# A change to a kernel

A Trainium2 kernel in raw Bass. Each change is traced through the code before it is run; then its result is given, and at the end why.

## The inputs

From the reference program:

~~~python
D_MODEL = 1024
BATCH = 1
SEQ = 256
DEPTH = 2
N_MIXERS = 4
N_META = 16
Q_BLOCK = 128
EPS = 1e-6
POOL_WINDOWS = (2, 4, 8, 16)
N_POOL_GROUPS = len(POOL_WINDOWS)
POOL_GROUP = D_MODEL // N_POOL_GROUPS
N_HEADS = 16
HEAD_DIM = D_MODEL // N_HEADS
MLA_HEADS = 16
MLA_Q_RANK = 384
MLA_KV_RANK = 256
MLA_NOPE = 64
MLA_ROPE = 32
MLA_V = 64
ROPE_THETA = 10000.0
D_FF = ((-(-8 * D_MODEL // 3) + 255) // 256) * 256
DEPTH_2 = 1
GRID_W = 64
CTX_LEN = 256
HEAD_DIM_2 = 64
NA_HEADS = 8
NA_WIDTH = NA_HEADS * HEAD_DIM_2
NA_WIN_H = 8
NA_WIN_W = 16
HY_WIDTH = D_MODEL // 2
HY_ORDER = 2
HY_SHORT = 3
HY_EMB = 33
HY_BANDS = (HY_EMB - 1) // 2
HY_FFN = 64
HY_FAST_DECAY = 0.3
HY_SLOW_DECAY = 1.5
HY_TARGET = 1e-2
HY_FILTER_SCALE = 0.008
HY_PROJ = (HY_ORDER + 1) * HY_WIDTH
FFN_HIDDEN = -(-(8 * D_MODEL) // (3 * 256)) * 256
N_MOD = 6
RMS_EPS = 1e-6
NEG_INF = -1e30
IN_WIDTH = 3 * NA_WIDTH + HY_PROJ + 2 * D_MODEL
_drawn_inputs = setup_inputs
def setup_inputs(seed=0):
    out = dict(first_inputs(seed))
    for name, value in second_inputs(seed + 1).items():
        if name != "x":
            out[name + "_2"] = value
    return out
def setup_inputs(seed=0):
    import zlib
    import numpy as np
    out = dict(_drawn_inputs(seed))
    spreads = {}
    factors = {'norm_mix': 2.685,
     'norm_ffn': 3.273,
     'pool_scale': 3.194,
     'final_norm': 2.719,
     'norm1_g_2': 8.0,
     'norm2_g_2': 31.6,
     'na_rpb_2': 64.0,
     'hy_conv_b_2': 8.0,
     'hy_sin_freq_2': 8.0,
     'final_g_2': 7.871}
    for name, (base, spread) in spreads.items():
        noise = np.random.default_rng([zlib.crc32(name.encode()), seed]).standard_normal(out[name].shape)
        drawn = base * np.exp(spread * noise) if base else spread * noise
        out[name] = __import__('jax').numpy.asarray(drawn.astype(out[name].dtype))
    for name, factor in factors.items():
        out[name] = (out[name] * factor).astype(out[name].dtype)
    return out
~~~

## The kernel

This version passes the check below. Parts that the changes do not touch are left out, as marked.

~~~python
from contextlib import ExitStack
import numpy as np
import concourse.bass as bass
from concourse import mybir
ACT = mybir.ActivationFunctionType
ALU = mybir.AluOpType
F32 = mybir.dt.float32
F32R = mybir.dt.float32r
BF16 = mybir.dt.bfloat16
LNEXP, SILU, EXPT = "natural_log_exp_and_others", "silu_and_others", "exp_and_others"
WARM = 20
LINES, STILL, MOVING, UNDER = 8, 2, 1, 0
# ... lines 13 to 15 left out
        self.sem, self.n, self.at = sem, 0, {}
# ... lines 17 to 19 left out
    def then_inc(self, signal, *moments, by=1):
        signal.n += by
        for m in moments:
            if self.inst is None:
                assert m not in signal.at, m
                signal.at[m] = signal.n
            assert signal.at[m] == signal.n, m
        if self.inst is not None:
            self.inst.then_inc(signal.sem, by)
class Engine:
    def __init__(self, e=None):
        self.e, self.seen, self.loaded = e, {}, None
        self.next_half, self.over, self.spent = 0, set(), 0
    def wait_ge(self, signal, moment):
        if self.e is None:
            return
        value = signal.at[moment]
        if self.seen.get(id(signal), 0) < value:
            self.e.wait_ge(signal.sem, value)
            self.seen[id(signal)] = value
# ... lines 40 to 44 left out
    def act(self, out, src, func, **kw):
        return Issued(self.e and self.e.activation(out, src, func, **kw))
    def tt(self, out, a, b, op):
        return Issued(self.e and self.e.tensor_tensor(out, a, b, op))
    def stt(self, out, in0, scalar, in1, op0, op1):
        return Issued(self.e and self.e.scalar_tensor_tensor(out=out, in0=in0, scalar=scalar, in1=in1, op0=op0, op1=op1))
    def ts(self, out, src, s1, s2, op0, op1=None):
        if op1 is None:
            return Issued(self.e and self.e.tensor_scalar(out, src, s1, s2, op0=op0))
        return Issued(self.e and self.e.tensor_scalar(out, src, s1, s2, op0=op0, op1=op1))
# ... lines 55 to 62 left out
    def mm(self, out, stat, mov, start, stop):
        return Issued(self.e and self.e.matmul(out, stat, mov, start=start, stop=stop))
    def tr(self, out, src, ident):
        return Issued(self.e and self.e.transpose(out, src, ident))
# ... lines 67 to 109 left out
class Stream:
# ... lines 111 to 154 left out
    def spent(self, name):
        return (self.base[name] + self.tiles[name]) // 8
    def slots(self):
        first, last = self.half_of(("gate", 0)), self.half_of(("out", 0))
        order = list(range(6))
        self.slot, self.before, holds = {}, {}, {}
# ... lines 161 to 190 left out
class Kernel:
# ... lines 192 to 194 left out
        self.S = {n: Signal(self.ctx.enter_context(nc.semaphore(n))) for n in SIGNALS}
        self.W = Stream()
# ... lines 197 to 199 left out
    def at(self, name, off, cols, dt=F32, parts=128):
        self.names += 1
        self.off[name] = off
        return self.nc.alloc_sbuf_tensor_at(f"{name}_{self.names}", [parts, cols], dt, offset=self.sb0 + off)
# ... lines 204 to 214 left out
    def line(self, off, r):
        a = (self.sb0 + off + 63) // 64
        return 64 * (a + (r - a) % LINES) - self.sb0
# ... lines 218 to 228 left out
        self.ident = self.cst[:, NCOLS:NCOLS + 128]
# ... lines 230 to 232 left out
        self.r0_off = o
# ... lines 234 to 237 left out
        self.small = put("small", 128)
# ... lines 239 to 251 left out
        self.ps = [self.ctx.enter_context(nc.psum_tensor(f"ps{i}", [128, 512], F32)) for i in range(8)]
# ... lines 253 to 308 left out
        before = self.W.raw_before[x]
# ... lines 310 to 344 left out
        src, load = self.source(use)
# ... lines 346 to 352 left out
    def casts(self, A, spent, most=None):
        W = self.W
# ... lines 355 to 361 left out
    def rest(self, E, use, signal):
        src, load = self.source(use)
        s = self.W.slot[use]
        E.wait_ge(self.S["w_hi"], use)
        E.tt(self.wl[s][:, :], src, self.wh[s][:, :].bitcast(F32), ALU.subtract).then_inc(signal, use)
    def rests(self, V, spent, late=False, most=None):
        W = self.W
        if late:
            V.spent, spent = spent, V.spent
        V.spent = max(V.spent, spent)
        end = W.halves if most is None else min(W.halves, V.next_half + most)
        while V.next_half < end:
            b = W.before[("half", V.next_half)]
            if b is not None and not (b[1] < spent if b[0] == "half" else b in V.over):
                break
            h = V.next_half
            if not self.on_pool(h):
                self.rest(V, ("half", h), self.S["w_lo"])
            V.next_half += 1
    def project(self, P, name, out, xh, xl, tile, lo=0, hi=None, wide=False):
        W = self.W
# ... lines 383 to 404 left out
    def memory_sb(self):
# ... lines 406 to 413 left out
        self.sk_ = [[area(f"k{n}{i}", T1, F32R, line=MOVING) for n in "hl"] for i in range(2)]
# ... lines 415 to 421 left out
        at = self.area(self.w0 + 12 * T1, self.w1)
        self.as_ = [at(f"a{i}", T1) for i in range(4)]
    def memory_context(self):
        put = self.area(self.line(self.w1, MOVING), self.w_tail)
        self.ada.append(self.cb[:, 1024:2048])
        self.CH, self.CL = put("ch", 2048, F32R), put("cl", 2048, F32R)
        self.ada += [self.at(f"ada{2 + i}", self.line(self.w1, MOVING) + 4096 * i, 1024)[:, :] for i in range(3)]
# ... lines 429 to 437 left out
    def memory_second(self):
# ... lines 439 to 443 left out
        w = self.area(self.w0 + 12 * T1, self.w1)
        self.rope, self.tmp = w("rope", 640), [w(f"tmp{i}", 256) for i in range(4)]
        w = self.area(self.w1, self.sb_end)
        nat = lambda i: (w(f"nath{i}", 512, F32R, line=UNDER), w(f"natl{i}", 512, F32R))
        self.nat = [nat(0), nat(1)]
        self.QQ = [tuple(w(f"nq{n}{i}", 256, F32R, line=STILL) for n in ("h", "l", "rh", "rl")) for i in range(2)]
        self.BB = [w(f"bias{i}", 512) for i in range(3)]
# ... lines 451 to 456 stand in the diff
        self.dftf = self.at("dftf", self.off["tmp4"], 512)
        self.khv = self.KH[:, :].rearrange("p (k c) -> p k c", k=4)
        self.klv = self.KL[:, :].rearrange("p (k c) -> p k c", k=4)
        self.vhv = self.VH[:, :].rearrange("p (k c) -> p k c", k=4)
        self.vlv = self.VL[:, :].rearrange("p (k c) -> p k c", k=4)
    def memory_tail(self):
        hb = self.area(self.h0, self.w0)
# ... lines 464 to 469 left out
        o = self.line(self.r0_off, STILL)
        self.FH, self.FL = self.at("fh", o, 512, F32R), self.at("fl", o + 2048, 512, F32R)
        self.GH, self.GL = self.at("gh", self.off["bias0"], 512, F32R), self.at("gl", self.off["s2"], 512, F32R)
        self.ksh = self.at("ksh", self.off["bias1"], 1024)
        z = self.line(self.off["nqh0"] - 64, MOVING)
# ... lines 475 to 481 left out
        put = self.area(self.line(self.w1, MOVING), self.sb_end)
# ... lines 483 to 493 left out
    def norm_square(self, A, N, d, t0, n, prev, table=None):
        S, x = self.S, self.x_tile(d, t0, n)
# ... lines 496 to 507 left out
        S = self.S
# ... lines 509 to 513 left out
        S = self.S
        ps = self.claim(P, 7, (S["norm_v"], ("u", N)))[:, :n]
# ... lines 516 to 520 left out
    def rsqrt_act(self, A, N, ps, n, prev):
        S, (a, b, c) = self.S, self.rt
# ... lines 523 to 526 left out
        A.act(a[:, :n], ps, ACT.Ln, bias=self.small[:, 96:97]).then_inc(S["norm_a"], ("ln", N))
        A.wait_ge(S["norm_a"], ("ln", N))
        A.act(b[:, :n], a[:, :n], ACT.Exp, scale=-0.5).then_inc(S["norm_a"], ("exp", N))
    def rsqrt_dve(self, V, N, R, ps, n):
        S, (a, b, c) = self.S, self.rt
# ... lines 532 to 536 left out
        V.ts(a[:, :n], c[:, :n], -0.5, 1.5, ALU.mult, ALU.add).then_inc(S["norm_v"], ("w", N))
# ... lines 538 to 540 left out
        A.act(self.xh(d, stride), self.x_tile(d, t0, n), ACT.Copy, scale=scale).then_inc(
            self.S["norm_a"], ("xh", N, d))
    def norm_lo(self, V, N, d, t0, n, scale, stride):
        V.wait_ge(self.S["norm_a"], ("xh", N, d))
        V.stt(self.xl(d, stride), self.x_tile(d, t0, n), scale, self.xh(d, stride).bitcast(F32), ALU.mult,
              ALU.subtract).then_inc(self.S["norm_v"], ("xl", N, d))
    def xl_ready(self, N):
        return lambda t: (self.S["norm_v"], ("xl", N, t))
    def add_x(self, V, N, d, t0, n, src, name, scale=None):
        S, x = self.S, self.x_tile(d, t0, n)
# ... lines 551 to 556 left out
        S = self.S
# ... lines 558 to 565 left out
        S = self.S
# ... lines 567 to 582 left out
    def start_dve(self, V):
        S, sm, X = self.S, self.small, self.X
# ... lines 585 to 600 left out
        V.ts(t, ss, 1.0 / 1024, 1e-6, ALU.mult, ALU.add).then_inc(S["st_v"], ("n0",))
# ... lines 602 to 607 left out
        V.ts(u, t, -0.5, 1.5, ALU.mult, ALU.add).then_inc(S["st_v"], ("n3",))
        V.wait_ge(S["st_v"], ("n3",))
        V.tt(sm[0:96, 84:87], u, y, ALU.mult).then_inc(S["st_v"], ("r",))
        for k in (0, 1):
            for j in range(3):
# ... lines 613 to 616 left out
                V.stt(self.al[j][:, c], self.xtok[j][:, c], sm[0:ROWS[j], 84 + j:85 + j],
                      self.ah[j][:, c].bitcast(F32), ALU.mult, ALU.subtract).then_inc(S["st_v"], ("al", k, j))
# ... lines 619 to 627 left out
        def low(d):
            V.wait_ge(S["st_a"], ("xh", d))
            V.stt(self.xl(d, T1), self.ps[POOLED[d]][:, :T1], sm[:, 88 + d:89 + d], self.xh(d, T1).bitcast(F32),
                  ALU.mult, ALU.subtract).then_inc(S["st_v"], ("xl", d))
# ... lines 632 to 654 left out
        S = self.S
# ... lines 656 to 658 left out
        S, n = self.S, 2 * T1
# ... lines 660 to 665 left out
        S = self.S
        ps = self.claim(P, 7, (S["norm_v"], ("u", "f0")))[:, :T1]
# ... lines 668 to 680 left out
        S, sm = self.S, self.small
# ... lines 682 to 733 left out
        S = self.S
# ... lines 735 to 762 left out
    def up_group(self, P, L, N, n, f, i, lo=0, hi=None):
        S, name = self.S, ("up", L, f, i)
# ... lines 765 to 769 left out
    def up_act(self, A, L, n, f, between=None):
        S, (g, u, hf) = self.S, self.fr[f % 2]
# ... lines 772 to 783 left out
        S = self.S
# ... lines 785 to 790 left out
    def up_dve(self, V, L, N, R, n, f, between=None, out=False):
        S, (g, u, hf) = self.S, self.fr[f % 2]
# ... lines 793 to 808 left out
        V.tt(self.H[L][1][:, s], hf[:, :n], self.H[L][0][:, s].bitcast(F32), ALU.subtract).then_inc(
            S["ffn_v"], ("hl", L, f))
    def down_group(self, P, L, N, n, d):
        S, name = self.S, ("down", L, d)
# ... lines 813 to 815 left out
    def first_pe(self, P):
        self.ring, self.banks = 0, (6, 3, 4, 0)
        up = lambda f, i, lo=0, hi=None: self.up_group(P, 0, "f0", T1, f, i, lo, hi)
        first = [(0, 0), (0, 1), (1, 0), (1, 1)]
# ... lines 820 to 844 left out
    def first_act(self, A):
        S = self.S
# ... lines 847 to 856 left out
        for f in range(FT):
            if f in (1, 5):
                self.mlp_act(A, f // 5)
            if f == 2:
                A.wait_ge(S["ld_cst"], ("load",))
                A.act(self.identb[:, :], self.ident, ACT.Copy).then_inc(S["st_a"], ("identb",))
# ... lines 863 to 880 left out
    def first_dve(self, V):
# ... lines 882 to 895 left out
        first = [(0, 0), (0, 1), (1, 0), (1, 1)]
# ... lines 897 to 912 left out
        S = self.S
# ... lines 914 to 930 left out
        S = self.S
# ... lines 932 to 938 left out
    def mlp_dve(self, V, layer, k):
        S, arg, tt, kk = self.S, self.farg, self.ftt, self.fkk
# ... lines 941 to 960 left out
        S = self.S
# ... lines 962 to 969 left out
    def mlp_rest(self, V):
        S = self.S
        V.wait_ge(S["filt_a"], ("hst",))
        V.tt(self.hst[64:128, :], self.hid[:, :], self.hst[0:64, :].bitcast(F32), ALU.subtract).then_inc(
# ... lines 974 to 977 left out
        S, W = self.S, self.W
# ... lines 979 to 981 left out
        for tt in (0, 1):
# ... lines 983 to 990 left out
        S, dc, c = self.S, self.decay[:, 512 * tt:512 * (tt + 1)], COLS["hy_m"] + tt
        before = (n, 0) if tt else (n - 1, 1)
# ... lines 993 to 1007 left out
    def taps_parts(self, V, n, tt):
        S, ev = self.S, self.even(tt)
# ... lines 1010 to 1016 left out
        V.tt(self.tf[:, :], self.tf[:, :], self.tg[:, :], ALU.subtract).then_inc(S["filt_v"], ("od", n, tt))
    def taps_low(self, V, n, tt):
        S, (hs, hl, ds, dl) = self.S, self.hsd
        s = slice(512 * tt, 512 * (tt + 1))
        V.wait_ge(S["filt_a"], ("hs", n, tt))
        V.tt(hl[:, s], self.even(tt)[:, :], hs[:, s].bitcast(F32), ALU.subtract).then_inc(S["filt_v"], ("hl", n, tt))
        V.wait_ge(S["filt_v"], ("od", n, tt))
        V.wait_ge(S["filt_a"], ("ds", n, tt))
        V.tt(dl[:, s], self.tf[:, :], ds[:, s].bitcast(F32), ALU.subtract).then_inc(S["filt_v"], ("dl", n, tt))
    def taps_act(self, A, n, tt):
        S, (hs, hl, ds, dl) = self.S, self.hsd
# ... lines 1028 to 1035 left out
        S = self.S
# ... lines 1037 to 1046 left out
        S = self.S
# ... lines 1048 to 1052 left out
        S = self.S
# ... lines 1054 to 1061 left out
        S = self.S
# ... lines 1063 to 1067 left out
        S = self.S
# ... lines 1069 to 1072 left out
        S, b = self.S, ADA_BUF[m]
        before = [i for i in range(m) if ADA_BUF[i] == b]
# ... lines 1075 to 1087 left out
    def ada_dve(self, V, name, place=0):
        S = self.S
        for m, part in ADA.get(name + (place,), ()):
# ... lines 1091 to 1095 left out
            elif part == 0:
                V.wait_ge(S["ada_a"], ("silu",))
                V.wait_ge(S[f"ld_at{b}"], ("ada", m))
                V.ttr(self.junk[:, :], w, self.cb[:, 0:1024], 1.0, 0.0, ALU.mult, ALU.add,
                      self.mod[:, m:m + 1]).then_inc(S["ada_v"], ("first", m))
            else:
                V.wait_ge(S["ada_v"], ("first", m))
# ... lines 1103 to 1105 left out
        S = self.S
# ... lines 1107 to 1110 left out
    def q_pe(self, P, p, lo=0, hi=None):
# ... lines 1112 to 1115 left out
    def kv_pe(self, P, k, p, lo=0, hi=None):
# ... lines 1117 to 1121 left out
        S, f = self.S, self.vf[p % 2]
# ... lines 1123 to 1133 left out
        S = self.S
# ... lines 1135 to 1148 left out
        S, a = self.S, self.as_[2 * h + qt]
# ... lines 1150 to 1163 left out
        S, out = self.S, self.ps[7][:, 256:512]
# ... lines 1165 to 1181 left out
    def sbo_pe(self, P, d, lo=0, hi=None):
        S = self.S
# ... lines 1184 to 1244 left out
        S = self.S
# ... lines 1246 to 1258 left out
        S, W = self.S, self.W
# ... lines 1260 to 1376 left out
    def sb_dve(self, V):
        S, W, R = self.S, self.W, self.R[0]
# ... lines 1379 to 1385 left out
        def ql(p, k):
# ... lines 1387 to 1390 left out
            V.tt(l[s, c], self.qf[p % 2][s, :], h[s, c].bitcast(F32), ALU.subtract).then_inc(S["sb_v"], ("ql", p, k))
# ... lines 1392 to 1398 left out
        def kl(p):
# ... lines 1400 to 1402 left out
            V.tt(l[:, :], self.kf[p % 2][:, :], h[:, :].bitcast(F32), ALU.subtract).then_inc(S["sb_v"], ("kl", p))
        def vl(p):
# ... lines 1405 to 1407 left out
            V.tt(self.pad(l), b[0:120, 0:256].rearrange("p (t k c) -> p t k c", t=2, k=2), self.pad(h).bitcast(F32),
                 ALU.subtract).then_inc(S["sb_v"], ("vl", p))
            for k in (0, 1):
                s, c = slice(32 * k, 32 * k + 32), slice(64 * k, 64 * k + 64)
                V.tt(tl[s, c], b[s, 256 + 64 * k:320 + 64 * k], th[s, c].bitcast(F32), ALU.subtract).then_inc(
# ... lines 1413 to 1427 left out
        def kept(p, h, qt):
            z, c, _ = part(p, h, qt)
            V.wait_ge(S["sb_v"], ("d2", p, h, qt))
            V.tt(c, z, c, ALU.subtract).then_inc(S["sb_v"], ("d3", p, h, qt))
        def atl(p, h):
            ah, al = self.sat[(2 * p + h) % 3]
            V.wait_ge(S["sb_a"], ("ath", p, h))
            V.tt(al[:, 128:512], self.ps[5 + h][0:120, 128:512], ah[:, 128:512].bitcast(F32), ALU.subtract).then_inc(
                S["sb_v"], ("atl", p, h))
        def ttl(p):
            th, tl = self.stail[p % 2]
            V.wait_ge(S["sb_a"], ("tth", p))
            V.tt(tl[:, :], self.ps[7][0:64, 0:TR], th[:, :].bitcast(F32), ALU.subtract).then_inc(
                S["sb_v"], ("ttl", p))
        def ol(p):
            c = slice(TR * p, TR * (p + 1))
            V.wait_ge(S["sb_a"], ("oh", p))
            V.tt(self.OL[:, c], self.ps[7][:, 256:512], self.OH[:, c].bitcast(F32), ALU.subtract).then_inc(
# ... lines 1446 to 1490 left out
    def layer1_pe(self, P):
        S = self.S
        up = lambda f, i, lo=0, hi=None: self.up_group(P, 1, "f1", TR, f, i, lo, hi)
        self.ring, self.banks = 0, (1, 2, 4, 3, 0)
        first = [(0, 0), (0, 1), (1, 0), (1, 1)]
# ... lines 1496 to 1512 left out
        S = self.S
        self.norm_sum(P, "x", TR)
        ps = self.claim(P, 5, (S["norm_v"], ("m",)))[:, :TR]
# ... lines 1516 to 1520 left out
        S, W = self.S, self.W
# ... lines 1522 to 1539 left out
        S, x = self.S, self.x_tile(d, M0, TR)
# ... lines 1541 to 1545 left out
        S = self.S
# ... lines 1547 to 1553 left out
        S = self.S
# ... lines 1555 to 1558 left out
    def ctx_dve(self, V, d):
        S = self.S
# ... lines 1561 to 1565 left out
        V.stt(t[:, :], self.ctxf[:, s], self.small[:, 8 + d:9 + d], self.crc[:, :], ALU.mult, ALU.mult).then_inc(
            S["ctx_v"], ("t", d))
    def ctx_lo(self, V, d):
        S, s = self.S, slice(TR * d, TR * (d + 1))
        V.wait_ge(S["ctx_a"], ("hi", d))
        V.stt(self.CL[:, s], self.ctmp[d % 2][:, :], self.mod[:, 48 + d:49 + d], self.CH[:, s].bitcast(F32), ALU.add,
              ALU.subtract).then_inc(S["ctx_v"], ("lo", d))
    def layer1_dve(self, V):
        S, W = self.S, self.W
# ... lines 1575 to 1580 left out
        for d in range(DT):
# ... lines 1582 to 1586 left out
            if d == 6:
                self.ada_bias(V, 47, (16, 32))
                self.gains(V, 16, (32, "g2_2", 16))
                V.ts(self.small[:, 24:32], self.mod[:, 16:24], 0.5, None, ALU.mult).then_inc(S["mod_v"], ("gains",))
# ... lines 1591 to 1600 left out
        S, m, s = self.S, self.mod, self.small
# ... lines 1602 to 1606 left out
        S = self.S
# ... lines 1608 to 1620 left out
    def key_ctx_pe(self, P, k):
        S, W = self.S, self.W
# ... lines 1623 to 1632 left out
        o.then_inc(S["na_p"], ("kc", k))
# ... lines 1634 to 1637 left out
    def perm_pe(self, P, kind, k):
        S = self.S
# ... lines 1640 to 1643 left out
        P.mm(b[:, :TR], self.rope[:, 512:640], f[:, :], True, True).then_inc(S["na_p"], ("perm", kind, k))
    def rot_f(self, kind, k):
        return self.tmp[3 * (k % 2) if kind == "k" else 0]
    def value_pe(self, P, c, side):
        S, W = self.S, self.W
# ... lines 1649 to 1652 left out
        for tt in (0, 1):
            i = 2 * side + tt
            bank = self.claim(P, 3 + i, (S["na_v"], ("vl", i))) if c == 0 else self.ps[3 + i]
            for j in (0, 1):
                k = 2 * c + j
                ts, ws = slice(128 * tt, 128 * (tt + 1)), slice(512 * j, 512 * (j + 1))
                P.wait_ge(*((S["ctx_v"], ("lo", k)) if side else (S["norm_v"], ("xl", "h", k))))
                P.mm(bank[:, :], ah[k][:, ts], self.wh[s][:, ws], k == 0, False)
                P.mm(bank[:, :], al[k][:, ts], self.wh[s][:, ws], False, False)
                o = P.mm(bank[:, :], ah[k][:, ts], self.wl[s][:, ws], False, k == 7)
            if c == 3 and not (side == 0 and tt == 1):
                o.then_inc(S["na_p"], ("v", i))
        if side == 0:
            o.then_inc(S["proj"], ("half", h))
    def query_pe(self, P, p):
        b = self.next_bank(P, ("nq", p), (self.S["na_a"], ("qf", p)))
        xh, xl = self.xs(TR)
        self.project(P, ("nq", p), b[:, :TR], xh, xl, self.xl_ready("h"))
    def hy_pe(self, P, c):
        b = self.next_bank(P, ("hy", c), (self.S["hy_v"], ("u2", c)))
        xh, xl = self.xs(TR)
        self.project(P, ("hy", c), b[:, :TR], xh, xl, self.xl_ready("h"))
    def hy_turn(self, P, c):
        S, t = self.S, self.tmp[3 + c % 2]
        b = self.next_bank(P, ("hyt", c), (S["hy_a"], ("z", c)))
        P.wait_ge(S["hy_v"], ("u2", c))
        P.tr(b[:, 0:128], t[:, 0:256:2], self.ident)
        P.tr(b[:, 128:256], t[:, 1:256:2], self.ident).then_inc(S["hy_p"], ("tr", c))
    def na_scores(self, P, p, h, qt):
        S, kk = self.S, 4 * p + 2 * h + qt
        uh, ul, rh, rl = self.QQ[h]
        bank, qc = self.claim(P, 3 + qt, (S["na_v"], ("min", kk))), slice(128 * qt, 128 * (qt + 1))
# ... lines 1685 to 1687 left out
        P.wait_ge(S["na_v"], ("qrl", p, h))
# ... lines 1689 to 1691 left out
            P.mm(bank[:, c], a[:, qc], self.klv[:, p, c], False, False)
            o = P.mm(bank[:, c], b[:, qc], self.khv[:, p, c], False, True)
        o.then_inc(S["na_p"], ("s", kk))
    def na_turn(self, P, p, h, qt):
        S, kk, hd = self.S, 4 * p + 2 * h + qt, 2 * p + h
        if qt == 0:
            self.claim(P, 5, (S["na_v"], ("atl", hd, 0)))
            self.claim(P, 6, (S["na_v"], ("atl", hd, 1)))
# ... lines 1700 to 1706 stand in the diff
        out = self.claim(P, 7, (S["na_v"], ("ol", hd)))[0:64, 0:256]
        vc = slice(64 * hd, 64 * (hd + 1))
        P.wait_ge(S["na_v"], ("vl", 3))
        for i in (0, 1):
            ah, al = self.nat[(2 * hd + i) % 3]
            P.wait_ge(S["na_v"], ("atl", hd, i))
            for j in (0, 1):
                kt, c = 2 * i + j, slice(256 * j, 256 * (j + 1))
                P.mm(out, self.vhv[:, kt, vc], ah[:, c], kt == 0, False)
                P.mm(out, self.vhv[:, kt, vc], al[:, c], False, False)
                o = P.mm(out, self.vlv[:, kt, vc], ah[:, c], False, kt == 3)
        o.then_inc(S["na_p"], ("av", hd))
# ... lines 1719 to 1765 left out
    def second_act(self, A):
        S, W = self.S, self.W
        first = W.half_of(("nk", 0))
        def kch(k):
            A.wait_ge(S["na_p"], ("kc", k))
# ... lines 1771 to 1787 left out
        def vh(i):
            A.wait_ge(*((S["proj"], ("half", first + 7)) if i == 1 else (S["na_p"], ("v", i))))
            A.act(self.vhv[:, i, :], self.ps[3 + i][:, :], ACT.Copy).then_inc(S["na_a"], ("vh", i))
        def qf(p):
# ... lines 1792 to 1795 left out
            A.wait_ge(S["proj"], ("nq", p))
            A.act(self.tmp[0][:, :], self.ps[self.bank[("nq", p)]][:, :TR], ACT.Copy, scale=ISQ).then_inc(
                S["na_a"], ("qf", p))
        def quh(p, h):
            s = slice(64 * h, 64 * h + 64)
            if p:
                A.wait_ge(S["na_p"], ("s", 4 * p - 3 + 2 * h))
# ... lines 1803 to 1809 left out
        def conv(c):
            t = self.G2[:, 256 * (c - 8):256 * (c - 7)] if c >= 8 else self.tmp[3 + c % 2][:, :]
            if 1 < c < 8:
                A.wait_ge(S["hy_p"], ("tr", c - 2))
            A.wait_ge(S["proj"], ("hy", c))
            A.act(t, self.ps[self.bank[("hy", c)]][:, :TR], ACT.Identity, bias=self.col("conv_b", c),
                  scale=self.col("conv_w", 12 + c)).then_inc(S["hy_a"], ("u", c))
        def turned(c):
            dst = (self.Z if c < 4 else self.G1)[:, :].rearrange("p (t c) -> p t c", t=2)
            A.wait_ge(S["hy_p"], ("tr", c))
            A.act(dst[:, :, 128 * (c % 4):128 * (c % 4 + 1)],
                  self.ps[self.bank[("hyt", c)]][:, 0:256].rearrange("p (t c) -> p t c", t=2), ACT.Copy).then_inc(
                S["hy_a"], ("z", c))
        def soft(kk):
            k, s = 32 + 4 * (kk % 8), self.SS[kk % 3]
            A.table(EXPT)
            A.wait_ge(S["na_v"], ("min", kk))
            A.act(s[:, :], s[:, :], ACT.Exp, bias=self.small[:, k:k + 1], scale=-1.0,
                  accum_out=self.small[:, k + 1:k + 2]).then_inc(S["na_a"], ("exp", kk))
        def ath(hd, i):
            if 2 * hd + i > 2:
                A.wait_ge(S["na_p"], ("av", (2 * hd + i - 3) // 2))
            else:
                A.wait_ge(S["na_p"], ("v", 3))
            A.wait_ge(S["na_p"], ("t", 2 * hd + 1))
            A.act(self.nat[(2 * hd + i) % 3][0][:, :], self.ps[5 + i][:, :], ACT.Copy).then_inc(
                S["na_a"], ("ath", hd, i))
        def oh(hd):
            p, h = hd // 2, hd % 2
            A.wait_ge(S["na_p"], ("av", hd))
# ... lines 1840 to 1844 left out
        self.casts(A, first)
        for k in range(1, 4):
            kch(k)
        for d in range(DT):
            xh(d)
        for k in range(4):
            kf(k)
            if k:
                krh(k - 1)
            self.casts(A, first + k + 1)
# ... lines 1855 to 1862 stand in the diff
            if p:
                oh(2 * p - 2)
                if 3 * p - 1 < 8:
# ... lines 1866 to 1871 stand in the diff
                oh(2 * p - 1)
            conv(3 * p + 1)
            self.casts(A, W.spent(("hy", 3 * p + 1)))
            if 3 * p < 8:
                turned(3 * p)
            soft(4 * p), soft(4 * p + 1)
            conv(3 * p + 2)
            self.casts(A, W.spent(("hy", 3 * p + 2)))
            if 3 * p + 1 < 8:
                turned(3 * p + 1)
            soft(4 * p + 2)
            ath(2 * p, 0), ath(2 * p, 1)
            if p < 3:
                soft(4 * p + 3)
        self.z_hi(A, 0, 0), self.z_hi(A, 0, 1)
        soft(15)
        self.gate_act(A, 0)
        oh(6)
        self.fwd_act(A, 0, 0)
        A.wait_ge(S["ld_dftg"], ("load",))
        A.wait_ge(S["na_v"], ("min", 15))
        A.act(self.GH[:, :], self.dftg[:, :], ACT.Copy).then_inc(S["hy_a"], ("tab", 1))
        ath(7, 0), ath(7, 1)
        self.gate_act(A, 1)
        self.fwd_act(A, 0, 1)
        oh(7)
    def second_dve(self, V):
        S, W, X = self.S, self.W, self.X
        first = W.half_of(("nk", 0))
        def kcl(k):
            V.wait_ge(S["na_a"], ("kch", k))
            V.tt(self.klv[:, k, 256:], self.ps[self.bank[("kc", k)]][:, :TR], self.khv[:, k, 256:].bitcast(F32),
                 ALU.subtract).then_inc(S["na_v"], ("kcl", k))
# ... lines 1905 to 1909 left out
        def mod(d):
# ... lines 1911 to 1914 left out
            V.stt(self.tmp[d % 5][:, :], self.x_tile(d, M0, TR), self.small[:, d:d + 1], self.R[1][:, :TR], ALU.mult,
                  ALU.mult).then_inc(S["na_v"], ("mod", d))
        def xl(d):
            V.wait_ge(S["norm_a"], ("xh", "h", d))
            V.stt(self.xl(d, TR), self.tmp[d % 5][:, :], self.mod[:, d:d + 1], self.xh(d, TR).bitcast(F32), ALU.add,
                  ALU.subtract).then_inc(S["norm_v"], ("xl", "h", d))
        def turn1(kind, k):
            V.wait_ge(S["ld_rope"], ("load",))
            V.wait_ge(S["na_a"], (kind + "f", k))
            if (kind, k) != ("k", 0):
                before = ("krl", k - 1) if kind == "k" else ("krl", 3) if k == 0 else ("qrl", k - 1, 1)
# ... lines 1926 to 1928 left out
        def turn2(kind, k):
            b = self.ps[self.bank[("perm", kind, k)]][:, :TR]
            V.wait_ge(S["na_p"], ("perm", kind, k))
            V.wait_ge(S["na_v"], ("r1", kind, k))
            V.tt(self.tmp[2][:, :], b, self.rope[:, 256:512], ALU.mult).then_inc(S["na_v"], ("rs", kind, k))
            V.wait_ge(S["na_v"], ("rs", kind, k))
            V.tt(self.tmp[1][:, :], self.tmp[1][:, :], self.tmp[2][:, :], ALU.add).then_inc(
                S["na_v"], ("rt", kind, k))
        def krl(k):
            V.wait_ge(S["na_a"], ("krh", k))
            V.tt(self.klv[:, k, 0:256], self.tmp[1][:, :], self.khv[:, k, 0:256].bitcast(F32), ALU.subtract).then_inc(
                S["na_v"], ("krl", k))
        def vl(i):
            V.wait_ge(S["na_a"], ("vh", i))
            V.tt(self.vlv[:, i, :], self.ps[3 + i][:, :], self.vhv[:, i, :].bitcast(F32), ALU.subtract).then_inc(
                S["na_v"], ("vl", i))
        def qul(p, h):
            s = slice(64 * h, 64 * h + 64)
            V.wait_ge(S["na_a"], ("quh", p, h))
            V.tt(self.QQ[h][1][s, :], self.tmp[0][s, :], self.QQ[h][0][s, :].bitcast(F32), ALU.subtract).then_inc(
                S["na_v"], ("qul", p, h))
        def qrl(p, h):
            s = slice(64 * h, 64 * h + 64)
            V.wait_ge(S["na_a"], ("qrh", p, h))
            V.tt(self.QQ[h][3][s, :], self.tmp[1][s, :], self.QQ[h][2][s, :].bitcast(F32), ALU.subtract).then_inc(
                S["na_v"], ("qrl", p, h))
        def conv(c):
            t = self.G2[:, 256 * (c - 8):256 * (c - 7)] if c >= 8 else self.tmp[3 + c % 2]
            b = self.ps[self.bank[("hy", c)]]
            V.wait_ge(S["hy_a"], ("u", c))
# ... lines 1959 to 1963 left out
        def least(kk):
            k = 32 + 4 * (kk % 8)
            if kk > 2:
                V.wait_ge(S["na_p"], ("t", kk - 3))
            V.wait_ge(S["na_v"], ("zero",))
            V.wait_ge(S["na_g"], ("b", kk))
            V.wait_ge(S["na_p"], ("s", kk))
# ... lines 1971 to 1981 stand in the diff
            V.tt(al[:, :], self.ps[5 + i][:, :], ah[:, :].bitcast(F32), ALU.subtract).then_inc(
                S["na_v"], ("atl", hd, i))
        def ol(hd):
            s, c = slice(64 * (hd % 2), 64 * (hd % 2) + 64), slice(256 * (hd // 2), 256 * (hd // 2 + 1))
            V.wait_ge(S["na_a"], ("oh", hd))
            V.tt(self.NL[s, c], self.ps[7][0:64, 0:256], self.NH[s, c].bitcast(F32), ALU.subtract).then_inc(
                S["na_v"], ("ol", hd))
# ... lines 1989 to 1991 left out
        self.rests(V, first)
# ... lines 1993 to 1998 left out
        for k in range(4):
            turn1("k", k)
            self.rests(V, first + k + 1)
            turn2("k", k), krl(k)
        V.wait_ge(S["na_p"], ("v", 3))
        for i, s in enumerate(self.QQ):
            for t in s:
                r0 = 64 * (1 - i)
# ... lines 2007 to 2028 stand in the diff
            self.rests(V, W.spent(("hy", 3 * p + 1)))
            least(4 * p), least(4 * p + 1), shares(4 * p), shares(4 * p + 1)
# ... lines 2031 to 2037 stand in the diff
        ol(6)
        self.fwd_split(V, 0, 0)
        self.rests(V, W.spent(("gate", 0)))
        V.wait_ge(S["hy_a"], ("tab", 1))
        V.wait_ge(S["na_p"], ("t", 14))
        V.tt(self.GL[:, :], self.dftg[:, :], self.GH[:, :].bitcast(F32), ALU.subtract).then_inc(S["hy_v"], ("tab", 1))
        atl(7, 0), atl(7, 1)
        self.fwd_products(V, 0, 0)
        self.fwd_sums(V, 0, 0)
        self.rests(V, W.spent(("gate", 1)))
        self.fwd_low(V, 0, 0)
        ol(7)
    def second_pool(self, G):
        S = self.S
# ... lines 2052 to 2060 left out
        G.dma(self.dftf[:, :], self.ins["dft1"][:, 0:512]).then_inc(S["ld_dftf"], ("load",), by=16)
# ... lines 2062 to 2065 left out
        for kk in range(16):
            hd, go = kk // 2, 128 if kk % 2 == 0 else 0
            G.wait_ge(S[f"ld_skew{hd % 2}"], ("head", hd))
            if kk > 2:
                G.wait_ge(S["na_v"], ("min", kk - 3))
            G.tt(self.BB[kk % 3][:, 0:256], self.skew[hd % 2][:, go:go + 256], self.cmask[:, :], ALU.add).then_inc(
                S["na_g"], ("b", kk))
            if kk % 2 and hd < 6:
                G.wait_ge(S["na_g"], ("b", kk))
# ... lines 2075 to 2085 left out
    def gate_pe(self, P, i):
        b = self.next_bank(P, ("gate", i), (self.S["hy_a"], ("gate", i)))
        xh, xl = self.xs(TR)
        self.project(P, ("gate", i), b[:, :TR], xh, xl, None)
    def gate_act(self, A, i):
# ... lines 2091 to 2093 left out
        A.act(dst, self.ps[self.bank[("gate", i)]][:, :TR], ACT.Tanh, scale=0.5).then_inc(self.S["hy_a"], ("gate", i))
# ... lines 2095 to 2099 left out
    def z_hi(self, A, n, half):
        S = self.S
        if n:
            A.wait_ge(S["hy_v"], ("z1", half))
        else:
            A.wait_ge(S["hy_a"], ("z", 3))
            A.wait_ge(S["na_p"], ("s", 15))
        A.act(self.zv(self.ZS[half][0]), self.z_part(half), ACT.Copy).then_inc(S["hy_a"], ("zh", n, half))
    def z_lo(self, V, n, half):
        S = self.S
        if n:
            V.wait_ge(S["hy_v"], ("z1", half))
        V.wait_ge(S["hy_a"], ("zh", n, half))
        zh, zl = self.ZS[half]
        V.tt(self.zv(zl), self.z_part(half), self.zv(zh).bitcast(F32), ALU.subtract).then_inc(
            S["hy_v"], ("zl", n, half))
    def z_next(self, V, half):
        S = self.S
        V.wait_ge(S["hy_a"], ("z", 7))
# ... lines 2119 to 2125 left out
    def fwd_before(self, n, half):
        if n:
            return self.S["hy_v"], ("yl", 0, half, 1)
        return (self.S["hy_v"], ("tab", 1)) if half else (self.S["na_v"], ("min", 15))
    def fwd_pe(self, P, n, half):
        S = self.S
        zh, zl = self.ZS[half]
        P.wait_ge(S["hy_v"], ("tab", 0))
# ... lines 2134 to 2146 left out
        S = self.S
# ... lines 2148 to 2157 left out
    def fwd_split(self, V, n, half):
        S = self.S
        be, a = self.ps[self.fwd_bank(0)], self.fwd_bufs(n, half)[0]
        V.wait_ge(*self.fwd_before(n, half))
        V.wait_ge(S["hy_a"], ("co", n, half))
        V.tt(a[:, :512], be[:, :], a[:, 512:], ALU.add).then_inc(S["hy_v"], ("u0", n, half))
        V.wait_ge(S["hy_v"], ("u0", n, half))
        V.tt(a[:, 512:], be[:, :], a[:, 512:], ALU.subtract).then_inc(S["hy_v"], ("u1", n, half))
    def fwd_products(self, V, n, half):
        S = self.S
# ... lines 2168 to 2174 left out
    def fwd_sums(self, V, n, half):
        S = self.S
        at, bt = self.fwd_bufs(n, half)
        a, b = self.pair(at), self.pair(bt)
        V.wait_ge(S["hy_v"], ("v1", n, half))
        V.tt(b[:, :, 0, :], b[:, :, 0, :], b[:, :, 1, :], ALU.subtract).then_inc(S["hy_v"], ("y1", n, half))
# ... lines 2181 to 2185 left out
        V.tt(at[:, 512:], bt[:, :512], bt[:, 512:], ALU.subtract).then_inc(S["hy_v"], ("w", n, half, 1))
    def fwd_low(self, V, n, half):
        S, a = self.S, self.fwd_bufs(n, half)[0]
        yh, yl = self.YS[half]
        for par in (0, 1):
            s = slice(512 * par, 512 * (par + 1))
            V.wait_ge(S["hy_v"], ("w", n, half, par))
            V.wait_ge(S["hy_a"], ("yh", n, half, par))
            V.tt(yl[:, s], a[:, s], yh[:, s].bitcast(F32), ALU.subtract).then_inc(S["hy_v"], ("yl", n, half, par))
    def fwd_high(self, A, n, half):
        S, a = self.S, self.fwd_bufs(n, half)[0]
        A.wait_ge(*((S["hy_p"], ("inv", 0, half)) if n else (S["na_p"], ("av", 7))))
        for par in (0, 1):
            s = slice(512 * par, 512 * (par + 1))
            A.wait_ge(S["hy_v"], ("w", n, half, par))
            A.act(self.YS[half][0][:, s], a[:, s], ACT.Copy).then_inc(S["hy_a"], ("yh", n, half, par))
    def inv_bank(self, n, half):
        return 5 + half
    def inv_pe(self, P, n, half):
        S = self.S
        yh, yl = self.YS[half]
        bank = self.claim(P, self.inv_bank(n, half), (S["hy_a"], ("inv", half)) if n else (S["hy_v"], ("z1", half)))
        P.wait_ge(S["hy_v"], ("tab", 1))
# ... lines 2209 to 2219 left out
        S = self.S
# ... lines 2221 to 2224 left out
    def hy_back(self, P, half):
        S, t = self.S, self.ab[4 * half]
        b = self.claim(P, 7, (S["hy_v"], ("gated", half)))
        P.wait_ge(S["hy_a"], ("inv", half))
# ... lines 2229 to 2234 left out
        S, t, c = self.S, self.ab[4 * half + 1], slice(512 * half, 512 * (half + 1))
# ... lines 2236 to 2239 left out
    def hy_hi(self, A, half):
        S, c = self.S, slice(512 * half, 512 * (half + 1))
        A.wait_ge(S["hy_v"], ("gated", half))
        A.act(self.YH[:, c], self.ab[4 * half + 1][:, :], ACT.Copy).then_inc(S["hy_a"], ("out", half))
    def hy_lo(self, V, half):
        S, c = self.S, slice(512 * half, 512 * (half + 1))
        V.wait_ge(S["hy_v"], ("gated", half))
        V.wait_ge(S["hy_a"], ("out", half))
        V.tt(self.YL[:, c], self.ab[4 * half + 1][:, :], self.YH[:, c].bitcast(F32), ALU.subtract).then_inc(
# ... lines 2249 to 2259 left out
    def out_proj_pe(self, P, d, lo=0, hi=None):
# ... lines 2261 to 2292 left out
    def tail_act(self, A):
        S, W = self.S, self.W
# ... lines 2295 to 2322 left out
        for d in range(DT):
# ... lines 2324 to 2328 left out
            A.act(self.MH[:, s], self.ab[(4 + d) % 8][:, :256], ACT.Copy).then_inc(S["hy_a"], ("mh", d))
# ... lines 2330 to 2337 left out
    def tail_dve(self, V):
        S, W = self.S, self.W
        rests = lambda n: self.rests(V, W.spent(("gate", n)))
# ... lines 2341 to 2370 left out
        for d in range(DT):
# ... lines 2372 to 2375 left out
            V.wait_ge(S["hy_a"], ("gate", d))
# ... lines 2377 to 2382 left out
        V.tt(self.pads()[:, :, 1:2], self.mod[:, 24:32].rearrange("p (d c) -> p d c", d=8),
             self.pads()[:, :, 0:1].bitcast(F32), ALU.subtract).then_inc(S["out_v"], ("shift",))
        def lower(d):
            s = slice(256 * d, 256 * (d + 1))
            V.wait_ge(S["hy_a"], ("mh", d))
            V.tt(self.ML[:, s], self.ab[(4 + d) % 8][:, :256], self.MH[:, s].bitcast(F32), ALU.subtract).then_inc(
                S["hy_v"], ("ml", d))
        for d in range(DT):
            s = slice(256 * d, 256 * (d + 1))
            V.wait_ge(S["hy_a"], ("gate", 8 + d))
# ... lines 2393 to 2410 left out
    def tail_pool(self, G):
        S = self.S
        G.wait_ge(S["na_p"], ("av", 7))
# ... lines 2414 to 2425 left out
    def last_group(self, P, f, i, lo=0, hi=None):
# ... lines 2427 to 2433 left out
    def last_pe(self, P):
        up = lambda f, i, lo=0, hi=None: self.last_group(P, f, i, lo, hi)
        self.ring, self.banks = 0, (3, 4, 6, 0, 1, 2, 5)
        first = [(0, 0), (0, 1), (1, 0), (1, 1)]
# ... lines 2438 to 2453 left out
        S, W = self.S, self.W
# ... lines 2455 to 2478 left out
    def last_dve(self, V):
        S, W, R, n = self.S, self.W, self.R[1], TR
        for f in range(FT):
# ... lines 2482 to 2498 left out
            V.tt(self.H[2][1][:, s], hf[:, :n], self.H[2][0][:, s].bitcast(F32), ALU.subtract).then_inc(
# ... lines 2500 to 2509 left out
        S, x = self.S, self.x_tile(d, M0, TR)
# ... lines 2511 to 2519 left out
        S = self.S
# ... lines 2521 to 2528 left out
        S = self.S
# ... lines 2530 to 2696 left out
~~~

## The check

Each version is built for the chip and then run in the instruction-level simulator with its race detector on. The run must end, and the outputs must be finite and agree with the reference within bounds. A version can fail by a data race, a semaphore race, a deadlock, NaN or inf, wrong values, a read of memory that it has not written, or a refusal by the build. The simulator fills memory that was never written with NaN and refuses most reads of bytes that still belong to an earlier tile. The race detector takes semaphore waits and drains, with what follows from them, as order. Queue order serves between TensorE's matmuls and transposes, except in the row-tile case below; on another engine it does not order a compute instruction's write after an earlier compute instruction's read, whatever the distance. It also counts as data races, when nothing orders them, two engines on one PSUM bank and 32-partition quadrant, reads included; two matmuls from different row tiles of one tiling mode into one bank and quadrant; and two Pool instructions in which different Q7 cores both read or both write the same 16 partitions, the cores being counted from each operand's start partition. A wait on an engine's compute instruction covers its earlier compute instructions. Most reads of SBUF or PSUM bytes last written under another tensor's name are refused, padding included.

## Change 1, to the kernel above

~~~diff
--- before.py
+++ after.py
@@ -451,6 +451,7 @@
         self.nat.append(nat(2))
         self.SS = [w(f"s{i}", 512) for i in range(3)]
         self.NH, self.NL = w("onh", 1024, F32R, line=MOVING), w("onl", 1024, F32R)
+        self.diag = [self.at("diag0", self.line(self.r0_off, STILL) + 4096, 128), w("diag1", 128)]
         w = self.area(self.x_end, self.x0 + 4 * DT * PAIR)
         self.skew.append(w("skew1", 384))
         self.tmp.append(w("tmp4", 256))
@@ -1700,7 +1701,8 @@
         P.wait_ge(S["na_v"], ("p", kk))
         for kt in range(4):
             c = 256 * (kt % 2) + 128 * qt
-            o = P.tr(self.ps[5 + kt // 2][:, c:c + 128], self.SS[kk % 3][:, 128 * kt:128 * (kt + 1)], self.ident)
+            o = P.mm(self.ps[5 + kt // 2][:, c:c + 128], self.SS[kk % 3][:, 128 * kt:128 * (kt + 1)],
+                     self.diag[kk % 2][:, :], True, True)
         o.then_inc(S["na_p"], ("t", kk))
     def na_av(self, P, hd):
         S = self.S
@@ -1855,8 +1857,6 @@
         krh(3)
         vh(2), vh(3), vh(0), vh(1)
         self.casts(A, first + 8)
-        A.wait_ge(S["ld_dftf"], ("load",))
-        A.act(self.FH[:, :], self.dftf[:, :], ACT.Copy).then_inc(S["hy_a"], ("tab", 0))
         for p in range(4):
             qf(p), quh(p, 0), quh(p, 1)
             self.casts(A, W.spent(("nq", p)))
@@ -1866,6 +1866,9 @@
                     turned(3 * p - 1)
                 ath(2 * p - 1, 0), ath(2 * p - 1, 1)
             conv(3 * p)
+            if p == 0:
+                A.wait_ge(S["ld_dftf"], ("load",))
+                A.act(self.FH[:, :], self.dftf[:, :], ACT.Copy).then_inc(S["hy_a"], ("tab", 0))
             self.casts(A, W.spent(("hy", 3 * p)))
             qrh(p, 0), qrh(p, 1)
             if p:
@@ -1971,11 +1974,14 @@
             V.ttr(self.SS[kk % 3][:, :], self.ps[3 + kk % 2][:, :], self.BB[kk % 3][:, :], -1.0, 3.0e38, ALU.add,
                   ALU.min, self.small[:, k:k + 1]).then_inc(S["na_v"], ("min", kk))
         def shares(kk):
-            k, s = 32 + 4 * (kk % 8), self.SS[kk % 3]
+            k = 32 + 4 * (kk % 8)
             V.wait_ge(S["na_a"], ("exp", kk))
             V.recip(self.small[:, k + 2:k + 3], self.small[:, k + 1:k + 2]).then_inc(S["na_v"], ("rec", kk))
             V.wait_ge(S["na_v"], ("rec", kk))
-            V.ts(s[:, :], s[:, :], self.small[:, k + 2:k + 3], None, ALU.mult).then_inc(S["na_v"], ("p", kk))
+            if kk > 1:
+                V.wait_ge(S["na_p"], ("t", kk - 2))
+            V.ts(self.diag[kk % 2][:, :], self.ident, self.small[:, k + 2:k + 3], None, ALU.mult).then_inc(
+                S["na_v"], ("p", kk))
         def atl(hd, i):
             ah, al = self.nat[(2 * hd + i) % 3]
             V.wait_ge(S["na_a"], ("ath", hd, i))
@@ -2007,22 +2013,25 @@
                 o = V.memset(t[r0:r0 + 64, :].bitcast(F32), 0.0)
         o.then_inc(S["na_v"], ("zero",))
         vl(2), vl(3), vl(0), vl(1)
-        self.rests(V, first + 8)
-        V.wait_ge(S["hy_a"], ("tab", 0))
-        V.tt(self.FL[:, :], self.dftf[:, :], self.FH[:, :].bitcast(F32), ALU.subtract).then_inc(S["hy_v"], ("tab", 0))
+        self.rests(V, first + 8, most=3)
         for p in range(4):
-            if p:
-                least(4 * p - 1), shares(4 * p - 1)
             qul(p, 0), qul(p, 1)
             turn1("q", p)
             if p:
                 ol(2 * p - 2)
-            self.rests(V, W.spent(("nq", p)))
             if p:
+                self.rests(V, W.spent(("nq", p)))
                 atl(2 * p - 1, 0), atl(2 * p - 1, 1)
             conv(3 * p)
-            turn2("q", p), qrl(p, 0), qrl(p, 1)
-            self.rests(V, W.spent(("hy", 3 * p)))
+            if p == 0:
+                V.wait_ge(S["hy_a"], ("tab", 0))
+                V.tt(self.FL[:, :], self.dftf[:, :], self.FH[:, :].bitcast(F32), ALU.subtract).then_inc(
+                    S["hy_v"], ("tab", 0))
+            turn2("q", p)
+            self.rests(V, W.spent(("nq" if p == 0 else "hy", 3 * p)))
+            qrl(p, 0), qrl(p, 1)
+            if p == 0:
+                self.rests(V, W.spent(("hy", 0)))
             if p:
                 ol(2 * p - 1)
             conv(3 * p + 1)
@@ -2031,7 +2040,11 @@
             conv(3 * p + 2)
             least(4 * p + 2)
             self.rests(V, W.spent(("hy", 3 * p + 2)))
+            if p < 3:
+                least(4 * p + 3)
             atl(2 * p, 0), atl(2 * p, 1), shares(4 * p + 2)
+            if p < 3:
+                shares(4 * p + 3)
         least(15)
         self.z_lo(V, 0, 0), self.z_lo(V, 0, 1)
         shares(15)
~~~

### Trace

1. The hunks in order.
 - `memory_second`: adds `diag`, two 128-column F32 tiles (512 bytes per partition). `diag0` is at `line(r0_off, STILL) + 4096`; `diag1` follows `onl`.
 - `na_turn`: `P.tr` against `ident` becomes `P.mm` against `diag[kk % 2]`, into banks 5 and 6.
 - `second_act`: the FH copy (`hy_a`, `("tab", 0)`) moves from before the loop to after `conv(0)`.
 - `shares`: the in-place scaling of `SS` becomes a write of `diag[kk % 2]`, with a wait on `("t", kk - 2)`.
 - `second_dve`: the FL write moves after `conv(0)`; some `rests` move and one gets `most=3`.
 - `least(4p+3)` and `shares(4p+3)` move from the start of trip p+1 to the end of trip p.

2. Is the arithmetic the same? The Trainium skill's TensorE page gives a matmul as lhsT.T @ rhs. With stationary `SS[:, 128kt:...]` as [query, key] and moving `diag` as [query, query], out[key, q] = SS[q, key] / sum[q]. That is the transposed, normalised tile. Off-diagonal terms are zero times finite exponentials. `ident` times a positive reciprocal is finite, because the row minimum gives exp(0) = 1 in each sum.

3. Operands. Both are F32 in SBUF over 128 partitions, and the output is F32 [128, 128] within one bank. `perm_pe` already multiplies F32 `rope` by an F32 tile. `start=True` clears a whole bank's written bits, but each of these matmuls is a complete group. Bank 5 takes kt 0 and 1, bank 6 takes kt 2 and 3, at columns 256·(kt%2)+128·qt. No later matmul adds onto those columns, so the clear loses nothing.

4. Does the PE read `SS` after the exponential? It waits only on `("p", kk)`. `shares` waits `("exp", kk)` on `na_a` before the reciprocal, and the `diag` write carrying `("p", kk)` follows a wait on `("rec", kk)`. So exp → rec → p → matmul is a chain of semaphores.

5. Reuse of `SS`: `least(kk)` still has `V.wait_ge(S["na_p"], ("t", kk - 3))`. For kk = 3 it waits t0, the last reader of `SS[0]`; for kk = 15, t12. `GL`, over `s2`, is written after `("t", 14)`, and 14 % 3 = 2.

6. Reuse of `diag`: kk = 0 and 1 write fresh halves. kk = 2 waits t0, kk = 7 waits t5, kk = 15 waits t13. The scalar column `small[k+2]` recurs after eight kk. For kk = 8, `rec` overwrites what the kk = 0 `diag` write read; `least(8)` waited t5, which follows p5, and p5 covers the earlier p0. No Vector read is left unordered before its overwrite.

7. Where do the `diag` bytes lie? FH and FL take o to o+4096, so `diag0` takes o+4096 to o+4608 and does not overlap them. The tiles after `r0_off` are left out. If `R` and the three `rt` tiles stand there, they are normalisation scratch whose layer use ends before `shares(0)`: `mod(d)` reads `R[1]` earlier and its increment is met through later waits. `diag1` extends the area by 512 bytes past `onl`; the total against `sb_end` cannot be formed. Each half is wholly written under its own name by `V.ts` before the PE reads it. `tail_pool` begins behind `("av", 7)`, which on the PE follows the last `diag` read. Other tail placement lines are left out.

8. Moved FH and FL. `dftf` is placed at `tmp4`, and `conv(c)` with odd c writes `tmp[4]`. Does `conv(1)` overwrite `dftf` before both reads? On ScalarE, FH stands before `conv(1)`, but queue order does not order that write after the read. FL reads on VectorE. Between them ScalarE runs `qrh(0, 0), qrh(0, 1)`, which consume the rotated query that VectorE finishes in `turn2` (`("rt", "q", 0)`), issued after FL. A wait there covers FL, and FL itself waited `("tab", 0)`, so the FH read is covered as well. The wait inside `qrh` is left out; `turn2` is the producer of its operand, `tmp[1]`. `conv(0)` uses `tmp[3]`, not `tmp[4]`.

9. Semaphore numbers: `hy_a` now gives u0 before tab 0. `then_inc` sets `signal.at[m]` in a first pass and asserts agreement later, so moved increments renumber their waits. `hy_a` stays with ScalarE and `hy_v` with VectorE.

10. Does delaying `rests` starve the PE? Going by the printed calls, `nk` and the values appear to take halves first to first+7, then nq0, hy0, hy1 and hy2 take first+8 to first+11. With six slots, the call at first+4 admits halves to about first+9, and `most=3` adds first+10 to first+12. V's `conv(0)` needs the hy0 half, already made. `turn2("q", 0)` needs only the permutation. The remaining half comes at `rests(nq 0)`. The slot ordering itself is left out, but no missing half shows.

11. FH and FL for a cycle: V's FL waits A's FH, which waits u0's position and the `dftf` load. V has already met u0 in its own `conv(0)`. A's `qrh` waits V's `turn2`, later on V. The order is acyclic. The load itself is on Pool and formerly had to be ready even sooner.

12. The moved `least(4p+3)`. For p = 0, V now runs least(2), rests, least(3), atl(0, 0), atl(0, 1), shares(2), shares(3). least(3) waits t0, s3 and b3. t0 follows shares(0), already done; b3 waits only min0; bank 4 for s3 needs min1, done. The open question is whether the PE issues s3 before av(0) or t2. If av(0) stood first, it would wait for `("atl", 0, i)`, now behind least(3), and a cycle would result; likewise t2 waits `("p", 2)`. The PE loop is left out, so the printed lines do not establish such a cycle. Middle trip p = 1: least(7) waits t4, given by shares(4) earlier. At p = 3 the guard omits it, and `least(15)` stays after the loop.

13. `shares(4p+3)` waits `("exp", 4p+3)`. ScalarE reaches `soft(4p+3)` after `ath(2p)`, which needs t(4p+1) and no later VectorE work. It also waits t(4p+1), satisfied by then. The next `na_turn` claims banks 5 and 6 after both `atl(2p)` writes, which precede `shares(4p+2)`. That closes without a cycle.

14. Weighing: the arithmetic, the `SS` and `diag` reuse, and the `dftf` overlay all close. The riskiest new access is the PE's read of `diag[kk % 2]` against its rewriting, closed by `V.wait_ge(S["na_p"], ("t", kk - 2))`. What remains is the unprinted PE order (deadlock) and the unprinted placement around `r0_off`. With no fault established, the version is expected to pass.

Verdict before the run: it passes the check (chance of passing: 77 in 100).

### Result

The version passed the check.

## Why change 1 passed

A near version failed with a data race:

~~~text
RaceCondition: Single-core race (core 0)
WRITE(tmp4_188_236) without proper synchronization with prior op WRITE(dftf_189_237) that updates ld_dftf to 16, but this WRITE only waited on ld_dftf >= 0. The prior op is SDMA packets on SWDGE queue 0 (qPoolDynamic) engines 0,1,2,3,4,5,6,7,8,9,10,11,12,13,14,15 (#20 on engine 0).
Prior Instruction I-13958 :  PL DMACopy wait:S[norm_v]>=61 out=[dt.float32@dftf_189_237_set:[[512, 128], [1, 512]]] in=[dt.float32@dft1_set:[[1024, 128], [1, 512]]] queue=qPoolDynamic mode=Copy oob_is_err=True cce_op=AluOpType.bypass single_packet=False ant_dge_precooked=False  update:S[ld_dftf]+=16
[cut]
~~~

From that version to this one:

~~~diff
--- before.py
+++ after.py
@@ -1867,4 +1867,7 @@
                 ath(2 * p - 1, 0), ath(2 * p - 1, 1)
             conv(3 * p)
+            if p == 0:
+                A.wait_ge(S["ld_dftf"], ("load",))
+                A.act(self.FH[:, :], self.dftf[:, :], ACT.Copy).then_inc(S["hy_a"], ("tab", 0))
             self.casts(A, W.spent(("hy", 3 * p)))
             qrh(p, 0), qrh(p, 1)
@@ -1884,7 +1887,4 @@
             if p < 3:
                 soft(4 * p + 3)
-            if p == 0:
-                A.wait_ge(S["ld_dftf"], ("load",))
-                A.act(self.FH[:, :], self.dftf[:, :], ACT.Copy).then_inc(S["hy_a"], ("tab", 0))
         self.z_hi(A, 0, 0), self.z_hi(A, 0, 1)
         soft(15)
@@ -2024,4 +2024,8 @@
                 atl(2 * p - 1, 0), atl(2 * p - 1, 1)
             conv(3 * p)
+            if p == 0:
+                V.wait_ge(S["hy_a"], ("tab", 0))
+                V.tt(self.FL[:, :], self.dftf[:, :], self.FH[:, :].bitcast(F32), ALU.subtract).then_inc(
+                    S["hy_v"], ("tab", 0))
             turn2("q", p)
             self.rests(V, W.spent(("nq" if p == 0 else "hy", 3 * p)))
@@ -2042,8 +2046,4 @@
             if p < 3:
                 shares(4 * p + 3)
-            if p == 0:
-                V.wait_ge(S["hy_a"], ("tab", 0))
-                V.tt(self.FL[:, :], self.dftf[:, :], self.FH[:, :].bitcast(F32), ALU.subtract).then_inc(
-                    S["hy_v"], ("tab", 0))
         least(15)
         self.z_lo(V, 0, 0), self.z_lo(V, 0, 1)
~~~

The fragile place is the overlay `self.dftf = self.at("dftf", self.off["tmp4"], 512)`. The Pool DMA fills `dftf` at the offset of `tmp4`, and ScalarE's `conv(1)` writes those bytes through `self.tmp[3 + c % 2]`, since 3 + 1 % 2 is 4.

In this version `A.wait_ge(S["ld_dftf"], ("load",))` and the `FH` copy follow `conv(0)`, which uses `tmp[3]`, and precede `conv(1)`. The load is therefore complete before ScalarE reuses `tmp4`. The `FL` subtraction also moves ahead of `turn2("q", 0)`. The Vector read can then be finished before `conv(1)` if `qrh` waits for that turn; its wait is left out.

The near version put both at the end of trip 0, after `conv(1)` and `conv(2)`. Its message names WRITE(tmp4_188_236) against the DMA's WRITE(dftf_189_237) and says the writer had "only waited on ld_dftf >= 0". The writer's instruction is cut, so `conv(1)` on ScalarE is the likely one.

The rule comes from the check: semaphore waits and drains, with what follows from them, count as order, and queue order serves between TensorE's matmuls and transposes, except in the row-tile case. The Trainium skill's DMA page agrees that a load has landed only at its full count. On a chip the near version would also read `dftf` after `conv(1)` had reused the bytes (not run).

The trace in hindsight. The forecast was right. Step 8 decided it: it found the overlay and ordered the `dftf` reads before `conv(1)`. It did not spell out the load against that write; step 11 names the load wait.

Step 8 is false in "`conv(c)` with odd c writes `tmp[4]`": only c = 1, 3, 5 and 7 do; 9 and 11 go to `G2`.
Step 12 is false in "b3 waits only min0": for kk = 3 Pool also waits `ld_skew1`, `("head", 1)`.

Step 14 ranks `diag` riskiest; the near run shows the overlay as a tested hazard.

Left-out lines or guesses carried step 7 (bytes after `r0_off`, `sb_end`), step 8 (the wait in `qrh`), step 10 (slots) and step 12 (PE order). The pass settles these for the simulator only.

To carry over. When a load's first use is moved and its buffer shares an offset with a rotating scratch tile, find the next write of that tile and check that the load's wait and every read are ordered before it.
